# A change to a kernel

A Trainium2 kernel in Tile. Each change is traced through the code before it is run; then its result is given, and at the end why.

## The inputs

From the reference program:

~~~python
D_MODEL = 1024
BATCH = 1
SEQ = 1024
DEPTH = 1
NSA_HEADS = 8
NSA_KV_GROUPS = 2
NSA_HPG = NSA_HEADS // NSA_KV_GROUPS
NSA_HEAD_DIM = 64
NSA_WIDTH = NSA_HEADS * NSA_HEAD_DIM
KV_WIDTH = NSA_KV_GROUPS * NSA_HEAD_DIM
CMP_BLOCK = 32
CMP_STRIDE = 16
CMP_HIDDEN = 128
SEL_BLOCK = 64
SEL_TOPK = 16
WINDOW = 512
Q_BLOCK = 128
S5_GROUP = 16
S5_WIDTH = 512
S5_GROUPS = S5_WIDTH // S5_GROUP
S5_STATE = 64
DT_MIN = 1e-3
DT_MAX = 1e-1
D_FF = 2816
CONV_WIDTH = 3
COLS_Q = NSA_WIDTH
COLS_KV = 6 * KV_WIDTH
COLS_NSA_GATE = 3 * NSA_HEADS
COLS_S5 = S5_WIDTH
COLS_MERGE = 2 * D_MODEL
IN_COLS = COLS_Q + COLS_KV + COLS_NSA_GATE + COLS_S5 + COLS_MERGE
LN_EPS = 1e-5
NEG_INF = -1e30
SEL_FORCE = 1e9
kernel_name = 'hybrid_nsa_s5_convffn_deepnorm_adaln'
_first_inputs = setup_inputs
_narrow_inputs = setup_inputs
~~~

The reference program's inputs, by name, type and shape:

~~~text
x: float32 [1, 1024, 1024]
c: float32 [1, 1024]
w_ada: float32 [1, 1024, 6144]
b_ada: float32 [1, 6144]
w_in: float32 [1, 1024, 3864]
pe_ck: float32 [1, 32, 64]
w_ck1: float32 [1, 32, 64, 128]
w_ck2: float32 [1, 128, 64]
pe_cv: float32 [1, 32, 64]
w_cv1: float32 [1, 32, 64, 128]
w_cv2: float32 [1, 128, 64]
w_nsa_out: float32 [1, 512, 1024]
s5_a_re: float32 [1, 32, 64]
s5_a_im: float32 [1, 32, 64]
s5_b_re: float32 [1, 32, 64, 16]
s5_b_im: float32 [1, 32, 64, 16]
s5_c_re: float32 [1, 32, 16, 64]
s5_c_im: float32 [1, 32, 16, 64]
s5_d: float32 [1, 32, 16]
s5_log_dt: float32 [1, 32]
w_s5_glu: float32 [1, 512, 2048]
w_o: float32 [1, 1024, 1024]
ln1_g: float32 [1, 1024]
ln1_b: float32 [1, 1024]
w_up: float32 [1, 1024, 5632]
conv_w: float32 [1, 3, 5632]
conv_b: float32 [1, 5632]
w_down: float32 [1, 2816, 1024]
ln2_g: float32 [1, 1024]
ln2_b: float32 [1, 1024]
~~~

## The kernel

This version passes the check below. Parts that the changes do not touch are left out, as marked.

~~~python
import math
from contextlib import ExitStack
import concourse.bass as bass
import concourse.tile as tile
from concourse import mybir
from concourse._compat import with_exitstack
from concourse.masks import make_identity
F32 = mybir.dt.float32
F32R = mybir.dt.float32r
I32 = mybir.dt.int32
AF = mybir.ActivationFunctionType
OP = mybir.AluOpType
PSUM = bass.MemoryType.PSUM
P = 128
T = 1024
D = 1024
KD = D // P
NT = T // P
# ... lines 19 to 21 left out
DFF = 2816
NF = DFF // P
NEG = -1.0e30
EPS = 1.0e-5
ALPHA = 2.0 ** 0.25
# ... lines 27 to 33 left out
):
    nc = tc.nc
    V, A, G, TE, SP = nc.vector, nc.scalar, nc.gpsimd, nc.tensor, nc.sync
    cst = ctx.enter_context(tc.tile_pool(name="cst", bufs=1))
    sp = ctx.enter_context(tc.tile_pool(name="sp", bufs=1))
    pp = ctx.enter_context(tc.tile_pool(name="pp", bufs=1, space=PSUM))
    dp = ctx.enter_context(tc.tile_pool(name="dp", bufs=1, space=bass.MemoryType.DRAM))
    def ap(t, off, *dims):
        return bass.AP(tensor=t.tensor, offset=t.offset + off, ap=[list(d) for d in dims])
    def At(shape, dt=F32, name="a"):
        return sp.tile(shape, dt, name=name, tag="A", bufs=4)
    def Bt(shape, dt=F32, name="b"):
        return sp.tile(shape, dt, name=name, tag="B", bufs=20)
    def Ct(shape, dt=F32, name="c"):
        return sp.tile(shape, dt, name=name, tag="C", bufs=4)
    def mm(name="mm"):
        return pp.tile([P, 1024], F32, name=name, tag="mm", bufs=2)
    def ps(shape=(P, 512), name="ps"):
        return pp.tile(list(shape), F32, name=name, tag="ps", bufs=4)
    def st(shape, name, bufs=2, dt=F32):
        return sp.tile(shape, dt, name=name, tag=name, bufs=bufs)
    bc = lambda a, shape: a.to_broadcast(list(shape))
    class Stream:
# ... lines 57 to 59 left out
        def add(self, pieces, shape, eng=None, dest=None, raw_only=False, scale=None):
            self.specs.append((pieces, shape, eng, dest, raw_only, scale))
            return len(self.specs) - 1
        def load(self, upto):
            while self.nl < min(upto, len(self.specs)):
                pieces, shape, eng, dest, _, _ = self.specs[self.nl]
# ... lines 66 to 68 left out
                    r = sp.tile([P] + list(shape), F32, name="wr", tag="wr", bufs=3)
# ... lines 70 to 73 left out
        def split(self, upto):
            while self.ns < min(upto, len(self.specs)):
                i = self.ns
                _, shape, eng, dest, raw_only, scale = self.specs[i]
# ... lines 78 to 103 left out
    W = Stream()
    def colw(w, ncols, c0, n, k0=0, nk=8):
        return ap(w, k0 * P * ncols + c0, [ncols, P], [P * ncols, nk], [1, n])
    def mm3(po, wh, wl, rh, rl, start, stop, skip=False):
        TE.matmul(po, wh, rh, start=start, stop=False, skip_group_check=skip)
        TE.matmul(po, wh, rl, start=False, stop=False, skip_group_check=skip)
        TE.matmul(po, wl, rh, start=False, stop=stop, skip_group_check=skip)
    ident = cst.tile([P, P], F32, name="ident")
# ... lines 112 to 153 left out
        elif kind in "cC":
# ... lines 155 to 158 left out
        for _ in range(n_late(kind, n) if (kind, n) != ("n", 1) else 0):
# ... lines 160 to 198 left out
        V.tensor_scalar(v, var, EPS, None, op0=OP.add)
# ... lines 200 to 203 left out
        V.scalar_tensor_tensor(dst, t, 1.5, dst, op0=OP.add, op1=OP.mult)
# ... lines 205 to 215 left out
    mod = cst.tile([P, 4, 8], F32, name="mod")
# ... lines 217 to 237 left out
    for c0 in range(0, NT, 4):
# ... lines 239 to 314 left out
    bias_t = lambda: sp.tile([P, 2176], F32, name="bias", tag="bias", bufs=1)
# ... lines 316 to 330 left out
        for a, src in enumerate((s5_c_re, s5_c_im)):
# ... lines 332 to 376 left out
        V.tensor_scalar(nn, nn, MAGIC, None, op0=OP.subtract)
# ... lines 378 to 383 left out
        V.tensor_scalar(q, nn, 0.25, MAGIC, op0=OP.mult, op1=OP.add)
        V.tensor_scalar(q, q, MAGIC, None, op0=OP.subtract)
        V.scalar_tensor_tensor(q, q, -4.0, nn, op0=OP.mult, op1=OP.add)
        V.tensor_mul(z, q, q)
        V.tensor_scalar(nn, z, 2.5, None, op0=OP.is_gt)
        V.scalar_tensor_tensor(nn, z, 0.5, nn, op0=OP.is_lt, op1=OP.subtract)
        V.scalar_tensor_tensor(q, z, 1.0, q, op0=OP.is_equal, op1=OP.mult)
# ... lines 391 to 394 left out
        V.scalar_tensor_tensor(a1, a1, 1.0, ang, op0=OP.add, op1=OP.mult)
# ... lines 396 to 398 left out
        V.tensor_scalar(a2, a2, 1.0, None, op0=OP.add)
# ... lines 400 to 478 left out
    x1_d = dp.tile([T, D], F32, name="x1_d")
# ... lines 480 to 518 left out
    def s5_steps():
# ... lines 520 to 561 left out
        E = ret.pop()
        for q4 in range(4):
# ... lines 564 to 623 left out
            e0, e1 = E[:, 0], E[:, 1]
# ... lines 625 to 643 left out
            X = Bt([P, 2, 4, P], name="s5X")
# ... lines 645 to 650 left out
            Sc = E = e0 = e1 = None
            yield 2.9
            for g2 in range(2):
                pr = slice(64 * g2, 64 * g2 + 64)
                V.tensor_sub(X[0:64, g2, :, N2], r0[pr, 0, :, N1], r0[pr, 1, :, N1])
                V.tensor_add(X[64:128, g2, :, N2], r1[pr, 0, :, N1], r1[pr, 1, :, N1])
                yield 2.3
            r0 = r1 = None
            if q4 < 3:
                yield from S["make_E"](q4 + 1, ret)
                E = ret.pop()
            else:
                yield None
            Y = Bt([P, 8, 2, 4, 16], name="s5Y")
            for sh in range(2):
                py = ps(name="s5py")
                for s2 in range(2):
                    s = 2 * sh + s2
                    o = 256 * s2
                    for g2 in range(2):
                        c0 = slice(o + P * g2, o + P * g2 + P)
                        TE.matmul(py[:, c0], U[:, g2, s], Tt[:, g2, s], start=(s2 == 0 and g2 == 0), stop=False,
                                  skip_group_check=True)
                        TE.matmul(py[:, c0], X[:, g2, s], S["VB"][:, g2, s], start=False, stop=True, skip_group_check=True)
                pyr = py.rearrange("p (s g j h) -> p s g j h", s=2, g=2, j=8)
                for g2 in range(2):
                    for s2 in range(2):
                        A.activation(Y[:, :, g2, 2 * sh + s2], pyr[:, s2, g2], AF.Gelu_apprx_tanh)
            A.dma_start(ap(ys_d, q4 * 1024, [4096, P], [1, 1024]), Y.rearrange("p j g s h -> p (j g s h)"))
            U = Tt = X = Y = py = pyr = None
    S5_US, N_HAND = 6.0, 18
    block, debt = [0], [0.0]
    def s5_block(budget):
        debt[0] = max(debt[0] - budget, -budget)
        while debt[0] < 0:
            t = next(s5, 0)
            if t == 0:
                break
            if t is None:
# ... lines 690 to 694 left out
    def gemmT(p, wh, wl, rh, rl, K):
        for h in range(2):
            if h:
                s5_block(S5_US)
            c0 = slice(512 * h, 512 * h + 512)
            for k in range(K):
                mm3(p[:, c0], wh[:, k], wl[:, k], rh(k)[:, c0], rl(k)[:, c0], k == 0, k == K - 1)
    def late(v, k, hold={}):
# ... lines 703 to 705 left out
        if k < KD - 1:
            return
        acc = hold.pop(v)
# ... lines 709 to 713 left out
        SP.dma_start(br, ap(b_ada, v * D, [0, 1], [1, D]))
        for h in range(2):
            p = ps(name="grow")
            TE.matmul(p[0:1], ones[:, 0:1], acc[:, 512 * h:512 * h + 512], start=True, stop=True)
            V.tensor_add(br[:, 512 * h:512 * h + 512], br[:, 512 * h:512 * h + 512], p[0:1])
        SP.dma_start(gr_d[gi:gi + 1], br)
    sgs = {}
    def z_gate(m):
        wh, wl = W.get(zm_i[m])
# ... lines 723 to 727 left out
        gemmT(sgs[m], wh, wl, hH, hL, KD)
    late_n = [0]
    def late_steps(kind, n):
        for _ in range(n_late(kind, n)):
            late(*lateada[late_n[0]])
            late_n[0] += 1
    def z_out(m):
        sg = Bt([P, 1024], name="sg")
        A.activation(sg, sgs.pop(m), AF.Tanh, scale=0.5)
# ... lines 737 to 740 left out
    def raw_kv(a):
        pe = pe_ck if a == 0 else pe_cv
        per = Bt([32, 2, 64], name="per")
        SP.dma_start(per, ap(pe, 0, [64, 32], [0, 2], [1, 64]))
        wh, wl = W.get(kc_i[a])
        p = mm("kc")
        gemmT(p, wh, wl, hH, hL, KD)
        pt = ps(name="pet")
        TE.transpose(pt[:, 0:32], per.rearrange("p a d -> p (a d)"), ident[0:32, 0:32])
        peT = Bt([P, 32], name="peT")
        V.tensor_copy(peT, pt[:, 0:32])
        R = [Bt([P, 8, 2, 64], name="cR") for _ in range(2)]
        for g in range(2):
            raw = p[64 * g:64 * g + 64].rearrange("p (m r) -> p r m", r=16)
            for par in range(2):
                o = slice(64 * par, 64 * par + 64)
# ... lines 757 to 762 left out
        for ab in range(2):
            for q in range(2):
                t = Bt([P, 4, 2, P], F32R, name="cRs")
                src = R[ab][:, 4 * q:4 * q + 4].rearrange("p r g m -> p r (g m)")
                A.activation(t[:, :, 0], src, AF.Copy)
                V.tensor_sub(t[:, :, 1], src, t[:, :, 0].bitcast(F32))
                Rs[a].append(t)
    ph_ = {}
    def compress_mm(a, ab):
        if ab == 0:
            ph_[a] = ps((P, 256), name="ph")
        w1h, w1l = W.get(ck1_i[a, ab])
# ... lines 775 to 779 left out
    def compress(a):
        compress_mm(a, 1)
        ph = ph_.pop(a)
        w2 = w_ck2 if a == 0 else w_cv2
        w2r = Bt([P, 64], name="w2r")
        SP.dma_start(w2r, ap(w2, 0, [64, P], [1, 64]))
        Rs[a] = None
        hx, hy = Bt([P, 2, P], name="chx"), Bt([P, P], name="chy")
        A.activation(hx[:, 0], ph[:, 128:256], AF.Copy)
        V.tensor_add(hx[:, 0], ph[:, 0:128], hx[:, 0])
        A.activation(hx[:, 1], hx[:, 0], AF.Tanh, scale=0.5)
        V.scalar_tensor_tensor(hy, hx[:, 1], 1.0, hx[:, 0], op0=OP.add, op1=OP.mult)
        V.tensor_scalar(hy, hy, 0.5, None, op0=OP.mult)
        hh, hl = Bt([P, P], F32R, name="chh"), Bt([P, P], F32R, name="chl")
        A.activation(hh, hy, AF.Copy)
        V.tensor_sub(hl, hy, hh.bitcast(F32))
        w2h, w2l = Bt([P, 2, 64], F32R, name="w2h"), Bt([P, 2, 64], F32R, name="w2l")
        for d in range(2):
            A.activation(w2h[:, d], w2r, AF.Copy)
            V.tensor_sub(w2l[:, d], w2r, w2h[:, d].bitcast(F32))
        if a == 0:
            pk = ps((P, P), name="pkc")
            mm3(pk, w2h.rearrange("p a d -> p (a d)"), w2l.rearrange("p a d -> p (a d)"), hh, hl, True, True)
            pk3 = pk.rearrange("p (g n) -> p g n", g=2)
            for g in range(2):
                A.activation(KH[0, g][:, 0:64], pk3[:, g], AF.Copy)
                V.tensor_sub(KL[0, g][:, 0:64], pk3[:, g], KH[0, g][:, 0:64].bitcast(F32))
        else:
            pv = ps((P, P), name="pvc")
            for g in range(2):
                s = slice(64 * g, 64 * g + 64)
                mm3(pv[0:64, s], hh[:, s], hl[:, s], w2h[:, 0], w2l[:, 0], True, True, skip=True)
            pv3 = pv[0:64].rearrange("p (g d) -> p g d", g=2)
            A.activation(vcs[0:64, :, 0:64], pv3, AF.Copy)
            V.tensor_sub(vcs[0:64, :, 64:128], pv3, vcs[0:64, :, 0:64].bitcast(F32))
    Vs = []
    gate = cst.tile([P, NT, 24], F32, name="gate")
    any_c = cst.tile([P, 1], F32, name="any_c")
    G.memset(any_c, 1.0)
    G.affine_select(any_c, any_c, pattern=[[0, 1]], compare_op=OP.is_ge, fill=0.0, base=-31, channel_multiplier=1)
    def values(th):
        Vs.extend(Bt([P, 2, 2, 2, P], F32R, name="Vs") for _ in range(2))
        pn = [ps((P, 280), name="pn") for _ in range(4)]
        for kk, (k0, nk) in enumerate(((0, 3), (3, 3), (6, 2))):
            wh, wl = W.get(nat_i[th, kk])
            for k2 in range(nk):
                k = k0 + k2
                for i4 in range(4):
                    c0 = slice(P * (4 * th + i4), P * (4 * th + i4) + P)
                    TE.matmul(pn[i4], hH(k)[:, c0], wh[:, k2], start=(k == 0), stop=False)
                    TE.matmul(pn[i4], hH(k)[:, c0], wl[:, k2], start=False, stop=False)
                    TE.matmul(pn[i4], hL(k)[:, c0], wh[:, k2], start=False, stop=(k == 7))
        for i4 in range(4):
            i = 4 * th + i4
            v = Vs[i // 2][:, i % 2]
            src = pn[i4][:, 0:256].rearrange("p (s g d) -> p s g d", s=2, g=2)
            A.activation(v[:, :, :, 0:64], src, AF.Copy)
            V.tensor_sub(v[:, :, :, 64:128], src, v[:, :, :, 0:64].bitcast(F32))
            A.activation(gate[:, i], pn[i4][:, 256:280], AF.Tanh, scale=0.5)
        gs = gate[:, 4 * th:4 * th + 4]
        V.tensor_scalar(gs, gs, 0.5, 0.5, op0=OP.mult, op1=OP.add)
        if th == 0:
            V.tensor_scalar(gate[:, 0, 0:24:3], gate[:, 0, 0:24:3], any_c, None, op0=OP.mult)
    KH, KL = {}, {}
    Q = {}
    def keys(b):
        wh, wl = W.get(kq_i["k", b])
        p = mm("kT")
        gemmT(p, wh, wl, hH, hL, KD)
        for g in range(2):
            if b == 0:
                KH[b, g], KL[b, g] = Ct([P, 1088], F32R, name="kh"), Ct([P, 1088], F32R, name="kl")
                kh, kl = KH[b, g][:, 64:], KL[b, g][:, 64:]
            else:
                kh, kl = KH[b, g], KL[b, g] = Bt([P, 1024], F32R, name="kh"), Bt([P, 1024], F32R, name="kl")
            src = p[64 * g:64 * g + 64]
            own, oth = slice(64 * g, 64 * g + 64), slice(64 - 64 * g, 128 - 64 * g)
            A.activation(kh[own], src, AF.Copy)
            A.activation(kh[oth], src, AF.Copy)
            V.tensor_sub(kl[own], src, kh[own].bitcast(F32))
            V.tensor_sub(kl[oth], src, kh[own].bitcast(F32))
    def queries(m):
        wh, wl = W.get(kq_i["q", m])
        p = mm("qT")
        gemmT(p, wh, wl, hH, hL, KD)
        for hh in range(2):
            q = Bt([P, 1024], F32R, name="q")
            own, oth = slice(64 * hh, 64 * hh + 64), slice(64 - 64 * hh, 128 - 64 * hh)
            sc = 0.125 * 2.0 ** (2 * m + hh)
            A.activation(q[own], p[own], AF.Copy, scale=sc)
# ... lines 870 to 872 left out
    with tc.manual_schedule(engines={V.engine, A.engine, G.engine, TE.engine}):
# ... lines 874 to 881 left out
    assert next(s5, 0) == 0
# ... lines 883 to 887 left out
    W.over_raw = False
# ... lines 889 to 894 left out
    G.tensor_scalar(bias0, bias0, 0.5, 1.0, op0=OP.mult, op1=OP.mult)
    sel_ = lambda a, pat, base, cm: G.affine_select(a, a, pattern=pat, compare_op=OP.is_ge, fill=NEG, base=base,
# ... lines 897 to 905 left out
    def stage1(hp, i, res):
# ... lines 907 to 912 left out
        joint = i < NT - 1
        if (hp, i) in EARLY:
            ts = [Bt([P, 1024], name="Pm") for _ in range(i + 1)]
# ... lines 916 to 921 left out
        ng = st([P, 2, 3], "ng", 3)
        dn = st([P, 2, 3], "dn", 3)
        fc = st([P, 2, 3], "fc", 3)
# ... lines 925 to 927 left out
        for ii in range(2):
# ... lines 929 to 931 left out
            def cmp_min(pc):
                V.tensor_tensor_reduce(Pm[ii][:, CC:CC + 64], pc, bt[:, BCM + 64 * i:BCM + 64 * i + 64], scale=sl,
                                       scalar=3.0e38, op0=OP.add, op1=OP.min, accum_out=ng[:, ii, 0:1])
            p = mm("Ss")
            b0, o = (0, 64) if joint else (64, 0)
            for c0 in range(0, ns + o, 512):
                c1 = min(ns + o, c0 + 512)
                TE.matmul(p[:, c0:c1], lq, KC0[:, b0 + c0:b0 + c1], start=True, stop=False)
                TE.matmul(p[:, c0:c1], lq, KC1[:, b0 + c0:b0 + c1], start=False, stop=True)
            V.tensor_tensor_reduce(Pm[ii][:, 0:ns], p[:, o:o + ns], bt[:, 1024 - ns:1024], scale=sl, scalar=3.0e38,
                                   op0=OP.add, op1=OP.min, accum_out=ng[:, ii, 1:2])
            if joint:
                cmp_min(p[:, 0:64])
            yield
            p = mm("Sw")
            for c0 in range(0, nw, 512):
                c1 = min(nw, c0 + 512)
                TE.matmul(p[:, c0:c1], lq, KH[1, g][:, k0 + c0:k0 + c1], start=True, stop=False, skip_group_check=True)
                TE.matmul(p[:, c0:c1], lq, KL[1, g][:, k0 + c0:k0 + c1], start=False, stop=True, skip_group_check=True)
# ... lines 951 to 953 left out
            V.tensor_tensor_reduce(Pm[ii][:, CW:CW + nw], p[:, 0:nw], bt[:, BW + 640 - nw:BW + 640], scale=sl,
                                   scalar=3.0e38, op0=OP.add, op1=OP.min, accum_out=ng[:, ii, 2:3])
# ... lines 956 to 958 left out
            for br, c0, n in rng:
                A.activation(Pm[ii][:, c0:c0 + n], Pm[ii][:, c0:c0 + n], AF.Exp, bias=ng[:, ii, br:br + 1], scale=-1.0,
                             accum_out=dn[:, ii, br:br + 1])
            V.reciprocal(fc[:, ii], dn[:, ii])
# ... lines 963 to 965 left out
            yield
# ... lines 967 to 969 left out
    def stage2(hp, i, res):
# ... lines 971 to 975 left out
        items.append((CC, vcs[:, g]))
        if i % 2 == 0:
            accs[hp] = ps(name="oacc")
        acc = accs[hp]
        a0 = 256 * (i % 2)
        def flush(gr, ptile, first, last):
            nmm = 2 * len(gr)
            n = 0
            for hl in range(2):
                for w, (_, vt) in enumerate(gr):
                    n += 1
                    TE.matmul(acc[:, a0:a0 + 256], vt, ptile[:, hl, 256 * w:256 * w + 256],
                              start=(first and n == 1), stop=(last and n == nmm), skip_group_check=True)
        pend = []
        for gi in range(0, len(items), 2):
            gr = items[gi:gi + 2]
            p = ps(name="pT")
            wt = 256 * len(gr)
            for w, (c0, _) in enumerate(gr):
                for e in range(2):
                    o = 256 * w + P * e
                    TE.transpose(p[:, o:o + P], Pm[e][:, c0:c0 + P], ident)
            pt = Ptr[:, pt_n[0] % 4]
            pt_n[0] += 1
            A.activation(pt[:, 0, 0:wt], p[:, 0:wt], AF.Copy)
            V.tensor_sub(pt[:, 1, 0:wt], p[:, 0:wt], pt[:, 0, 0:wt].bitcast(F32))
            if len(pend) == 2:
                flush(*pend.pop(0), False)
            pend.append((gr, pt, gi == 0))
            yield
        while pend:
            flush(*pend.pop(0), len(pend) == 0)
        if i % 2 == 1:
# ... lines 1009 to 1012 left out
            tmp = sp.tile([64, 512], F32, name="otmp", tag="misc", bufs=2)
            A.activation(tmp, acc[64:128], AF.Copy)
# ... lines 1015 to 1018 left out
        if i == IORD[hp][-1]:
# ... lines 1020 to 1023 left out
            oT.pop((hp, "y"))
            Q[2 * hp] = Q[2 * hp + 1] = None
    def merge(a, na, b, nb):
        da = db = 0
        while da < na or db < nb:
            if db >= nb or (da < na and da * nb <= db * na):
                next(a, None)
                da += 1
            else:
                next(b, None)
                db += 1
        for _ in a:
            pass
        for _ in b:
            pass
    yr, yT = {}, []
    def load_y(kt):
        yr[kt] = Bt([P, 8, P], name="yr")
        for b in range(2):
            SP.dma_start(yr[kt][:, :, 64 * b:64 * b + 64],
                         ap(ys_d, (2 * (kt % 2) + b) * 1024 + (kt // 2) * 64, [4096, P], [128, 8], [1, 64]))
    def make_yT(kt):
        yh, yl = (Ct if kt < 2 else Bt)([P, 1024], F32R, name="yh"), Bt([P, 1024], F32R, name="yl")
        for jh in range(2):
            p = ps(name="pyT")
            for j4 in range(4):
                j = 4 * jh + j4
                TE.transpose(p[:, P * j4:P * j4 + P], yr[kt][:, j], ident)
            src = p.rearrange("p (j c) -> p j c", j=4)
            dst = lambda t: t.rearrange("p (c j) -> p j c", j=8)[:, 4 * jh:4 * jh + 4]
            A.activation(dst(yh), src, AF.Copy)
            V.tensor_sub(dst(yl), src, dst(yh).bitcast(F32))
        yr.pop(kt)
        yT.append((yh, yl))
    units = [(hp, i) for hp in range(NH // 2) for i in IORD[hp]]
    res = [dict() for _ in units]
    for n in range(AHEAD):
        for _ in stage1(*units[n], res[n]):
# ... lines 1062 to 1066 left out
    for n, u in enumerate(units):
# ... lines 1068 to 1071 left out
        else:
            for _ in s2:
                pass
        res[n].clear()
# ... lines 1076 to 1080 left out
    KH = KL = Q = Vs = Ptr = None
    def brow(dst, src, off):
        SP.dma_start(dst, ap(src, off, [0, P], [1, D]))
    b1, g1b = bias_t(), Bt([P, 1024], name="g1b")
    l1g, l1b = b1[:, 0:1024], b1[:, 1024:2048]
    brow(g1b, gr_d, 0)
    V.tensor_scalar(g1b, g1b, 0.5, None, op0=OP.mult)
    brow(l1g, ln1_g, 0)
    brow(l1b, ln1_b, 0)
    W.scales[0] = g1b
    mixF = [At([P, 8, 512], name="mixF") for _ in range(2)]
    sgs = {}
    def load_sg(d):
        if d < KD:
            ga, gb = Bt([P, 1024], name="ga"), Bt([P, 1024], name="gb")
            SP.dma_start(ga, zm_d[d])
            SP.dma_start(gb, zm_d[8 + d])
            sgs[d] = (ga, gb)
    def split_mix(i, khs=(0, 1)):
        for kh in khs:
            ms = Bt([P, 2, 4, P], F32R, "ms")
            src = mixF[i // 4][:, 4 * kh:4 * kh + 4, P * (i % 4):P * (i % 4) + P]
            A.activation(ms[:, 0], src, AF.Copy)
            G.tensor_sub(ms[:, 1], src, ms[:, 0].bitcast(F32))
            mss.setdefault(i, []).append(ms)
    mss = {}
    load_sg(0)
    wo = []
    for d in range(KD):
        ga, gb = sgs.pop(d)
        wa = W.get(p3_i[d][0])
# ... lines 1112 to 1115 left out
        wb = W.get(p3_i[d][1])
        load_sg(d + 1)
        V.scalar_tensor_tensor(ga, ga, 1.0, pa, op0=OP.add, op1=OP.mult)
        s2 = Ct([P, 1024], name="s2")
        for h in range(2):
            c0 = slice(512 * h, 512 * h + 512)
            pg = ps(name="zg2")
            for k in range(4):
                mm3(pg, wb[0][:, k], wb[1][:, k], yT[k][0][:, c0], yT[k][1][:, c0], k == 0, k == 3)
            A.activation(s2[:, c0], pg, AF.Tanh, scale=0.5)
            V.scalar_tensor_tensor(s2[:, c0], s2[:, c0], 1.0, pz[:, c0], op0=OP.add, op1=OP.mult)
            V.scalar_tensor_tensor(s2[:, c0], gb[:, c0], 1.0, s2[:, c0], op0=OP.add, op1=OP.mult)
            V.scalar_tensor_tensor(mixF[h][:, d], s2[:, c0], 0.5, ga[:, c0], op0=OP.mult, op1=OP.add)
        if 2 <= d < 6:
            wo.append(W.get(wo_i[d - 2]))
        if d == 5:
            split_mix(0, (0,))
    oT = yT = None
    wo += [W.get(i) for i in wo_i[4:]]
    h2s, ops, y0 = {}, {}, []
    OPA = (3, 5, 6, 7)
    def operand(j):
        if j in OPA:
            t = At([P, 2, 4, 512], F32R, "h2a")
# ... lines 1140 to 1146 stand in the diff
            if t is not None:
                pass
# ... lines 1149 to 1196 stand in the diff
            set_operand(j, q, a, b, op, V, V, c0, c1, a if j != 2 else None)
    def ln_scale(src):
        m = st([P, 2], "lnm")
        rs = st([P, 1], "lnr")
        nm = st([P, 1], "lnn")
        stats(m, src)
        rsqrt(rs, m[:, 1:2], 1)
        V.scalar_tensor_tensor(nm, m[:, 0:1], -1.0, rs, op0=OP.mult, op1=OP.mult)
        return m, rs, nm
    def ln_affine(dst, src, gm, bt):
        mv_ = st([P, 2], "lnm")
        rs = st([P, 1], "lnr")
        stats(mv_, src)
        V.scalar_tensor_tensor(dst, src, mv_[:, 0:1], gm, op0=OP.subtract, op1=OP.mult)
        rsqrt(rs, mv_[:, 1:2], 1)
        V.scalar_tensor_tensor(dst, dst, rs, bt, op0=OP.mult, op1=OP.add)
    def normalize(dst, src, split=False):
        m, rs, nm = ln_scale(src)
        if split:
# ... lines 1216 to 1221 stand in the diff
        if tag == "B":
            return Bt([P, 2, 4, P], F32R, name=name)
        return sp.tile([P, 2, 4, P], F32R, name=name, tag=tag, bufs=2)
    lo, hi = slice(0, 512), slice(512, 1024)
    f32 = lambda t: t.bitcast(F32)
    class Pair:
        def __init__(self, f):
            self.f, self.w, self.bank, self.taken, self.t, self.cv = f, {}, {}, set(), None, {}
            self.e = V if f < 2 else G
            self.c1 = W.get(up_i[f][0], ahead=1 if f < 2 else 3, split=1)
        def low(self):
            self.c0 = W.get(up_i[self.f][1], ahead=1 if self.f < 1 else 3, split=1)
        def plain(self, es):
            w = self.w
            if 1 in es:
                self.t12 = wtile("wh", "uh"), wtile("wl", "ul")
            h, l = self.t12
            for e in es:
                src = self.c1[:, 4:8] if e else self.c0[:, 0:4]
                A.activation(h[:, e], src, AF.Copy)
# ... lines 1242 to 1263 stand in the diff
            self.less_hi(es)
            self.less_lo(es)
        def cross_add(self):
            self.us1 = sp.tile([P, 4, P], F32, name="us1", tag="misc", bufs=2)
            V.tensor_add(self.us1, self.c0[:, 0:4], self.c1[:, 4:8])
        def cross_hl(self):
            t, us1 = wtile("C", "u1"), self.us1
            A.activation(t[:, 0], us1, AF.Copy)
            self.e.tensor_sub(t[:, 1], us1, f32(t[:, 0]))
# ... lines 1273 to 1280 stand in the diff
            A.activation(h, t, AF.Copy)
            self.e.tensor_sub(l, t, f32(h))
            self.w[6], self.w[7] = (h[:, 0], l[:, 0]), (h[:, 1], l[:, 1])
# ... lines 1284 to 1293 stand in the diff
            if bk in "YZ" and "Y" not in self.bank:
                p = mm("up")
                self.bank["Y"], self.bank["Z"] = p[:, 0:512], p[:, 512:]
            elif bk not in self.bank:
                self.bank[bk] = ps(name="up" + bk)
            po = self.bank[bk][:, c]
            wh, wl = self.w[j] if part == 0 else self.w.pop(j)
            for q in range(4):
                h, l = (t[:, c] for t in ops[j][q])
                TE.matmul(po, wh[:, q], h, start=(q == 0 and j not in (3, 4, 7)), stop=False, skip_group_check=True)
                TE.matmul(po, wh[:, q], l, start=False, stop=False, skip_group_check=True)
                TE.matmul(po, wl[:, q], h, start=False, stop=(q == 3), skip_group_check=True)
# ... lines 1306 to 1320 stand in the diff
            m = self.f + NF * e
            A.activation(self.cv[e][:, half], src, AF.Identity, bias=cw[:, 3, m:m + 1], scale=cw[:, 2, m:m + 1])
        def taps(self, e, half, src):
            m, dst, c = self.f + NF * e, self.cv[e], half.start
            for d in (1, 2):
                V.scalar_tensor_tensor(dst[:, c + d:c + 512], src[:, 0:512 - d], cw[:, 2 - d, m:m + 1],
                                       dst[:, c + d:c + 512], op0=OP.mult, op1=OP.add)
        def seam(self, e, src):
            m, dst = self.f + NF * e, self.cv[e]
            for d in (1, 2):
                V.scalar_tensor_tensor(dst[:, 512:512 + d], src[:, 512 - d:512], cw[:, 2 - d, m:m + 1],
                                       dst[:, 512:512 + d], op0=OP.mult, op1=OP.add)
        def value_hi(self):
            t, _ = self.parts()
            Z = self.bank["Z"]
            self.tap0(0, hi, Z)
            V.tensor_sub(t, Z, t)
            self.taps(0, hi, Z)
        def value_lo(self):
            t, _ = self.parts()
            X = self.bank["X"]
            V.tensor_add(X, X, t)
            self.tap0(0, lo, X)
            self.taps(0, lo, X)
            self.seam(0, X)
        def gate_sum(self):
            _, r = self.parts()
            V.tensor_add(r, self.bank["V"], r)
        def gate(self):
            _, r = self.parts()
            Y, g = self.bank["Y"], self.bank["V"]
            V.tensor_add(g, Y, r)
            self.tap0(1, lo, Y)
            self.tap0(1, hi, g)
            self.taps(1, lo, Y)
            self.taps(1, hi, g)
            self.seam(1, Y)
        def out(self):
            cv = self.cv
            A.activation(cv[1], cv[1], AF.Silu)
            G.tensor_mul(cv[0], cv[0], cv[1])
            SP.dma_start(ff_d[self.f], cv[0])
    cw = cst.tile([P, 4, 2 * NF], F32, name="cw")
    for a in range(2):
        crow = sp.tile([88, P], F32, name="crow", tag="misc", bufs=2)
        if a == 0:
            SP.dma_start(crow, ap(conv_w, 0, [P, 88], [1, P]))
        else:
            SP.dma_start(crow[0:44], ap(conv_w, 4 * DFF, [P, 44], [1, P]))
            SP.dma_start(crow[44:88], ap(conv_b, 0, [P, 44], [1, P]))
        p = ps(name="cwp")
        TE.transpose(p[:, 0:88], crow, ident[0:88, 0:88])
# ... lines 1373 to 1415 stand in the diff
        while len(ff_l) < min(n, NF):
            t = Bt([P, 1024], F32R, name="fl")
            SP.dma_start(t.bitcast(F32), ff_d[len(ff_l)])
            ff_l.append(t)
    ff_l = []
    def prep_down(f):
        load_ff(f + 1)
        fh, fl = Bt([P, 1024], F32R, name="fh"), ff_l[f]
        ff_l[f] = None
        A.activation(fh, fl.bitcast(F32), AF.Copy)
        V.tensor_sub(fl, fl.bitcast(F32), fh.bitcast(F32))
        ffs[f] = (fh, fl), W.get(dn_i[f], ahead=2, split=1)
        load_ff(f + 1 + 0)
    def down(p, fs, i, n):
        s = slice(512 * n, 512 * n + 512)
        c0 = slice(P * i, P * i + P)
        for e, f in enumerate(fs):
# ... lines 1433 to 1436 left out
    def out_rows(i):
        f = facc[i]
        if i == NT - 1:
            mv_ = st([P, 2], "lnm")
            rs = st([P, 1], "lnr")
            stats(mv_, f)
            V.scalar_tensor_tensor(f, f, mv_[:, 0:1], l2g, op0=OP.subtract, op1=OP.mult)
            rsqrt(rs, mv_[:, 1:2], 1)
            CUT = (512,)
            for q, (a, b) in enumerate(zip((0,) + CUT, CUT + (1024,))):
                V.scalar_tensor_tensor(f[:, a:b], f[:, a:b], rs, l2b[:, a:b], op0=OP.mult, op1=OP.add)
                (A if q % 2 else SP).dma_start(ap(out, i * P * D + a, [D, P], [1, b - a]), f[:, a:b])
            return
        m, rs, nm = ln_scale(f)
        A.activation(f, f, AF.Identity, bias=nm, scale=rs)
        V.tensor_mul(f[:, 0:512], f[:, 0:512], l2g[:, 0:512])
# ... lines 1453 to 1482 stand in the diff
    y0 = y1 = None
    pairs[1].cross_add()
    pairs[1].cross_hl()
    pairs[1].sums_add()
    pairs[1].sums_hl()
    def step(f):
        pr, last = pairs[f], pairs.pop(f - 1)
        nx = None
        if f < NF - 1:
            nx = pairs[f + 1] = Pair(f + 1)
            nx.low()
        pr.product(2)
        last.gate()
        last.out()
        pr.product(5)
        pr.take(2)
        if nx:
            nx.cross_add()
            nx.less_sub((0, 1))
            nx.cross_hl()
            nx.less_hi((0, 1))
        pr.take(5)
        if nx:
            nx.plain((1, 0))
            nx.sums_add()
        pr.product(1)
        pr.take(1)
        if nx:
            nx.less_lo((0, 1))
        pr.product(4)
        pr.value_hi()
        pr.product(7)
        pr.value_lo()
        pr.product(6)
        pr.gate_sum()
        if nx:
            nx.sums_hl()
        pr.product(3)
    def step1():
        pr, last = pairs[1], pairs.pop(0)
        nx = pairs[2] = Pair(2)
        nx.low()
        pr.product(1, take=False)
        last.value_hi()
        last.value_lo()
        pr.take(1)
        nx.plain((0, 1))
        pr.product(6)
        last.gate_sum()
        last.gate()
        last.out()
        pr.product(7)
        nx.cross_add()
        nx.less_sub((0, 1))
        nx.cross_hl()
        nx.less_hi((0, 1))
        pr.value_hi()
        nx.sums_add()
        nx.less_lo((0, 1))
# ... lines 1542 to 1551 stand in the diff
    brow(g2b, gr_d, D)
    W.scales[1] = g2b
    load_ff(len(DG[0]))
    for f_ in DG[0]:
        prep_down(f_)
    facc = [Ct([P, 1024], name="facc") if i % 4 < 2 else
            sp.tile([P, 1024], F32, name="facc", tag=("wh", "wl")[i % 2], bufs=2) for i in range(NT)]
    for i in range(NT):
        SP.dma_start(facc[i], ap(x1_d, i * P * D, [D, P], [1, D]))
    pr.gate()
    pr.out()
    snaps = None
    b1 = bias_t()
    l2g, l2b = b1[:, 0:1024], b1[:, 1024:2048]
    brow(l2g, ln2_g, 0)
    brow(l2b, ln2_b, 0)
    for g, fs in enumerate(DG):
        nxt = list(DG[g + 1]) if g + 1 < len(DG) else []
        for i in range(NT):
            if nxt:
                prep_down(nxt.pop(0))
            for n in range(2):
                p = ps(name="dn")
                down(p, fs, i, n)
                s = slice(512 * n, 512 * n + 512)
                V.scalar_tensor_tensor(facc[i][:, s], facc[i][:, s], ALPHA if g == 0 else 1.0, p, op0=OP.mult, op1=OP.add)
            if g == len(DG) - 1:
                out_rows(i)
        for f in fs:
            ffs.pop(f)
# ... lines 1582 to 1585 left out
def kernel(**inputs):
# ... lines 1587 to 1593 left out
    for name in _INS:
        a = _np.ascontiguousarray(inputs[name])
        arrays[f"in_{name}_dram"] = a
        args.append(nc.dram_tensor(f"in_{name}_dram", a.shape, _mybir.dt.from_np(a.dtype), kind="ExternalInput").ap())
    for i, (shape, dtype) in enumerate(_OUTS):
        dt = _mybir.dt.from_np(_np.dtype(dtype))
        args.append(nc.dram_tensor(f"out_{i}_dram", shape, dt, kind="ExternalOutput").ap())
# ... lines 1601 to 1605 left out
~~~

## The check

Each version is built for the chip and then run in the instruction-level simulator with its race detector on. The run must end, and the outputs must be finite and agree with the reference within bounds. A version can fail by a data race, a semaphore race, a deadlock, NaN or inf, wrong values, a read of memory that it has not written, or a refusal by the build. The simulator fills memory that was never written with NaN and refuses most reads of bytes that still belong to an earlier tile. Tile gives a tile its slot at its first write; tiles of one tag take their slots in the order in which the code first writes them, while other ready work may be reordered; a deadlock over slots is found when the kernel is built.

## Change 1, to the kernel above

~~~diff
--- before.py
+++ after.py
@@ -1140,7 +1140,6 @@
             ops[j] = [(t[:, 0, q], t[:, 1, q]) for q in range(4)]
         else:
             ops[j] = [(t[:, 0], t[:, 1]) for t in [Bt([P, 2, 512], F32R, "h2b") for _ in range(4)]]
-    sum_n = [0]
     def set_operand(j, q, a, b=None, op=None, e0=None, e1=None, c0=0, c1=512, t=None):
         hi, lo = (t[:, c0:c1] for t in ops[j][q])
         if b is not None:
@@ -1149,48 +1148,43 @@
             elif c1 - c0 == 512:
                 t = sp.tile([P, 512], F32, name="h2s", tag="misc", bufs=2)
             else:
-                sum_n[0] += 1
-                o = 1024 + 256 * (sum_n[0] % 4)
-                t = snaps[:, o:o + 256]
+                t = sp.tile([P, 256], F32, name="h2s", tag="misc", bufs=2)
             e0.tensor_tensor(t, a, b, op=op)
             a = t
         A.activation(hi, a, AF.Copy)
         e1.tensor_sub(lo, a, hi.bitcast(F32))
-    def h2_rows(i0, ni, ys):
+    def h2_rows(i0, ni, ys, q):
         n = P * ni
-        for q in range(4):
-            p = ps(name="h2p")
-            if ni == 4:
-                p1 = ps(name="h2p")
-            for e in range(2):
-                k = q + 4 * e
-                pe = (p, p1)[e] if ni == 4 else p[:, n * e:n * e + n]
-                for i4 in range(ni):
-                    TE.transpose(pe[:, P * i4:P * i4 + P], h2s[i0 + i4][:, P * k:P * k + P], ident)
-                A.activation(ys[q][e], pe, AF.Identity, bias=mod[:, 3, k:k + 1], scale=mod[:, 2, k:k + 1])
-        for i4 in range(ni):
-            h2s.pop(i0 + i4)
-    def h2_first():
-        y0.extend((t[:, 0], t[:, 1]) for t in [Bt([P, 2, 512], name="h2y") for _ in range(4)])
-        h2_rows(0, 4, y0)
-        operand(5)
-        for q in range(4):
-            e0, e1 = (G, G)
-            set_operand(5, q, y0[q][0], y0[q][1], OP.add, e0, e1)
-    def h2_second():
-        operand(3)
-        for q in range(4):
-            set_operand(3, q, y0[q][0], e1=G)
-    y1 = []
-    def h2_next(part):
-        if part == 0:
+        p = ps(name="h2p")
+        if ni == 4:
+            p1 = ps(name="h2p")
+        for e in range(2):
+            k = q + 4 * e
+            pe = (p, p1)[e] if ni == 4 else p[:, n * e:n * e + n]
+            for i4 in range(ni):
+                TE.transpose(pe[:, P * i4:P * i4 + P], h2s[i0 + i4][:, P * k:P * k + P], ident)
+            A.activation(ys[q][e], pe, AF.Identity, bias=mod[:, 3, k:k + 1], scale=mod[:, 2, k:k + 1])
+    y1, part0 = [], []
+    def h2_first(q):
+        if q == 0:
+            y0.extend((t[:, 0], t[:, 1]) for t in [Bt([P, 2, 512], name="h2y") for _ in range(4)])
+        h2_rows(0, 4, y0, q)
+    def h2_next(part, q):
+        if part == 0 and q == 0:
             y1.extend((t[:, 0], t[:, 1]) for t in [Bt([P, 2, 512], name="h2y") for _ in range(4)])
         c = slice(256 * part, 256 * part + 256)
-        h2_rows(4 + 2 * part, 2, [(a[:, c], b[:, c]) for a, b in y1])
-    def h2_sums(j, c0=0, c1=512):
+        h2_rows(4 + 2 * part, 2, [(a[:, c], b[:, c]) for a, b in y1], q)
+    def h2_op(j, q):
         if j not in ops:
             operand(j)
-        for q in range(4):
+        if j == 5:
+            set_operand(5, q, y0[q][0], y0[q][1], OP.add, V, V)
+        else:
+            set_operand(3, q, y0[q][0], e1=V)
+    def h2_sums(j, c0=0, c1=512, qs=range(4)):
+        if j not in ops:
+            operand(j)
+        for q in qs:
             (a11, a12), (a21, a22) = (t[:, c0:c1] for t in y0[q]), (t[:, c0:c1] for t in y1[q])
             a, b, op = {2: (a21, a22, OP.add), 1: (a11, a22, OP.add), 4: (a22, None, None),
                         6: (a21, a11, OP.subtract), 7: (a12, a22, OP.subtract)}[j]
@@ -1216,6 +1210,34 @@
             V.tensor_scalar(dst[:, 0:512], src[:, 0:512], rs, nm, op0=OP.mult, op1=OP.add)
         c0 = 512 if split else 0
         A.activation(dst[:, c0:], src[:, c0:], AF.Identity, bias=nm, scale=rs)
+    def row_norms(hr, xi, p, i, split):
+        s, m = st([P, 4], "lns"), st([P, 4], "lnm4")
+        v, t, rs = st([P, 2], "lnv"), st([P, 2], "lnt"), st([P, 2], "lnr2")
+        def inv_std(k):
+            c = slice(k, k + 1)
+            V.tensor_scalar(v[:, c], s[:, 2 * k + 1:2 * k + 2], 1.0 / D, EPS, op0=OP.mult, op1=OP.add)
+            A.activation(t[:, c], v[:, c], AF.Sqrt)
+            V.reciprocal(rs[:, c], t[:, c])
+            V.tensor_mul(t[:, c], rs[:, c], rs[:, c])
+            V.scalar_tensor_tensor(t[:, c], t[:, c], -0.5, v[:, c], op0=OP.mult, op1=OP.mult)
+            V.scalar_tensor_tensor(rs[:, c], t[:, c], 1.5, rs[:, c], op0=OP.add, op1=OP.mult)
+        V.scalar_tensor_tensor(hr, xi, ALPHA, p, op0=OP.mult, op1=OP.add, accum_out=s[:, 0:1])
+        V.tensor_scalar(m[:, 0:1], s[:, 0:1], -1.0 / D, None, op0=OP.mult)
+        A.activation(p, hr, AF.Square, bias=m[:, 0:1], accum_out=s[:, 1:2])
+        V.scalar_tensor_tensor(xi, hr, m[:, 0:1], l1g, op0=OP.add, op1=OP.mult)
+        yield
+        inv_std(0)
+        V.scalar_tensor_tensor(xi, xi, rs[:, 0:1], l1b, op0=OP.mult, op1=OP.add, accum_out=s[:, 2:3])
+        V.tensor_scalar(m[:, 1:2], s[:, 2:3], -1.0 / D, None, op0=OP.mult)
+        SP.dma_start(ap(x1_d, i * P * D, [D, P], [1, D]), xi)
+        A.activation(hr, xi, AF.Square, bias=m[:, 1:2], accum_out=s[:, 3:4])
+        yield
+        inv_std(1)
+        V.tensor_mul(m[:, 2:3], m[:, 1:2], rs[:, 1:2])
+        if split:
+            V.tensor_scalar(hr[:, 0:512], xi[:, 0:512], rs[:, 1:2], m[:, 2:3], op0=OP.mult, op1=OP.add)
+        c0 = 512 if split else 0
+        A.activation(hr[:, c0:], xi[:, c0:], AF.Identity, bias=m[:, 2:3], scale=rs[:, 1:2])
     def wtile(tag, name):
         if tag == "C":
             return Ct([P, 2, 4, P], F32R, name=name)
@@ -1242,22 +1264,26 @@
                 self.e.tensor_sub(l[:, e], src, f32(h[:, e]))
                 w[5 if e else 2] = h[:, e], l[:, e]
         def less_sub(self, es):
+            if self.f < 2:
+                t = sp.tile([P, 4, P], F32, name="ush", tag="misc", bufs=2)
+                self.us = {e: t for e in es}
+            elif 0 in es:
+                self.us = Bt([P, 2, 4, P], name="us")
             if 0 in es:
-                self.us = Bt([P, 2, 4, P], name="us")
                 self.t34 = wtile("C", "uh"), wtile("B", "ul")
             for e in es:
                 src = self.c0 if e else self.c1
-                V.tensor_sub(self.us[:, e], src[:, 4 * e:4 * e + 4], src[:, 4 - 4 * e:8 - 4 * e])
+                V.tensor_sub(self.us[e] if self.f < 2 else self.us[:, e], src[:, 4 * e:4 * e + 4], src[:, 4 - 4 * e:8 - 4 * e])
         def less_hi(self, es):
             v = slice(None) if len(es) == 2 else es[0]
-            A.activation(self.t34[0][:, v], self.us[:, v], AF.Copy)
+            A.activation(self.t34[0][:, v], self.us[v] if self.f < 2 else self.us[:, v], AF.Copy)
         def less_lo(self, es):
             h, l = self.t34
             v = slice(None) if len(es) == 2 else es[0]
-            V.tensor_sub(l[:, v], self.us[:, v], f32(h[:, v]))
+            V.tensor_sub(l[:, v], self.us[v] if self.f < 2 else self.us[:, v], f32(h[:, v]))
             for e in es:
                 self.w[3 + e] = h[:, e], l[:, e]
-            if 1 in es:
+            if self.f < 2 or 1 in es:
                 self.us = None
         def less(self, es):
             self.less_sub(es)
@@ -1273,8 +1299,12 @@
             self.w[1] = t[:, 0], t[:, 1]
             self.us1 = None
         def sums_add(self):
-            self.us2 = Bt([P, 2, 4, P], name="us")
-            V.tensor_add(self.us2.rearrange("p a k c -> p (a k) c"), self.c0, self.c1)
+            if self.f < 2:
+                V.tensor_add(self.c0, self.c0, self.c1)
+                self.us2 = self.c0.rearrange("p (a k) c -> p a k c", a=2)
+            else:
+                self.us2 = Bt([P, 2, 4, P], name="us")
+                V.tensor_add(self.us2.rearrange("p a k c -> p (a k) c"), self.c0, self.c1)
             self.c0 = self.c1 = None
         def sums_hl(self):
             h, l, t = wtile("wh", "uh"), wtile("wl", "ul"), self.us2
@@ -1284,10 +1314,7 @@
             self.us2 = None
         def parts(self):
             o = 1024 * (self.f % 2)
-            if self.t is None:
-                self.t = (sp.tile([P, 512], F32, name="upt", tag="misc", bufs=2) if self.f == 1 else
-                          snaps[:, o:o + 512])
-            return self.t, snaps[:, o + 512:o + 1024]
+            return snaps[:, o:o + 512], snaps[:, o + 512:o + 1024]
         def product(self, j, part=None, take=True):
             c = slice(0, 512) if part is None else slice(256 * part, 256 * part + 256)
             bk = "Z" if j in (2, 4) else "Y" if j in (3, 5) else "X" if j in (1, 7) else "V"
@@ -1306,15 +1333,21 @@
             if take and self.f < 2 and j in (1, 2, 5):
                 self.take(j, c)
         def take(self, j, c=slice(0, 512)):
+            po = self.bank["Z" if j == 2 else "Y" if j == 5 else "X"][:, c]
+            first = j != 1 and 7 - j not in self.taken
+            if first and self.f < 2:
+                self.t = part0[0][:, 512 * self.f:512 * self.f + 512]
+                A.activation(self.t, po, AF.Copy)
+                self.taken.add(j)
+                return
             t, r = self.parts()
-            po = self.bank["Z" if j == 2 else "Y" if j == 5 else "X"][:, c]
             if j == 1:
                 V.tensor_sub(r, po, t)
-            elif 7 - j in self.taken:
-                V.tensor_add(t[:, c], po, t[:, c])
+            elif first:
+                A.activation(t[:, c], po, AF.Copy)
+                self.taken.add(j)
             else:
-                A.activation(t[:, c], po, AF.Copy)
-            self.taken.add(j)
+                V.tensor_add(t[:, c], po, (t if self.t is None else self.t)[:, c])
         def tap0(self, e, half, src):
             if e not in self.cv:
                 self.cv[e] = Bt([P, 1024], name="cv")
@@ -1373,43 +1406,78 @@
         V.tensor_copy(cw[:, 2 * a:2 * a + 2], p[:, 0:88].rearrange("p (a b) -> p a b", a=2))
     split_mix(0, (1,))
     pairs = {}
-    for i in range(NT):
-        half, i4 = i // 4, i % 4
+    def row(i, fill, late):
         xi = Bt([P, 1024], name="xi")
         SP.dma_start(xi, ap(x, i * P * D, [D, P], [1, D]))
         p = mm("wo")
-        c0 = slice(P * i4, P * i4 + P)
-        for kh, ms in enumerate(mss.pop(i)):
-            for k4 in range(4):
-                k = 4 * kh + k4
-                for n in range(2):
-                    s = slice(512 * n, 512 * n + 512)
-                    TE.matmul(p[:, s], ms[:, 0, k4], wo[k][0][:, s], start=(k == 0), stop=False)
-                    TE.matmul(p[:, s], ms[:, 0, k4], wo[k][1][:, s], start=False, stop=False)
-                    TE.matmul(p[:, s], ms[:, 1, k4], wo[k][0][:, s], start=False, stop=(k == KD - 1))
-        if i + 1 < NT:
-            split_mix(i + 1)
-        hr = (Ct if i < 6 else Bt)([P, 1024], name="hr")
-        V.scalar_tensor_tensor(hr, xi, ALPHA, p, op0=OP.mult, op1=OP.add)
-        ln_affine(xi, hr, l1g, l1b)
-        SP.dma_start(ap(x1_d, i * P * D, [D, P], [1, D]), xi)
-        normalize(hr, xi, i == NT - 1)
+        msl = mss.pop(i)
+        for k in range(KD):
+            ms, k4 = msl[k // 4], k % 4
+            for n in range(2):
+                s = slice(512 * n, 512 * n + 512)
+                TE.matmul(p[:, s], ms[:, 0, k4], wo[k][0][:, s], start=(k == 0), stop=False)
+                TE.matmul(p[:, s], ms[:, 0, k4], wo[k][1][:, s], start=False, stop=False)
+                TE.matmul(p[:, s], ms[:, 1, k4], wo[k][0][:, s], start=False, stop=(k == KD - 1))
+            if k % 2:
+                for g in fill[k // 2]:
+                    g()
+        ms = None
+        msl.clear()
+        if i == NT - 1:
+            wo.clear()
+        hr = (Ct if i < 4 or i in (5, 6) else Bt)([P, 1024], name="hr")
         h2s[i] = hr
-        if i == 4:
-            h2_first()
-        if i == 6:
-            h2_second()
-            h2_next(0)
-            for f in range(2):
-                pairs[f] = Pair(f)
-                pairs[f].plain((1,))
-                pairs[f].less((0,))
-                if f == 0:
-                    pairs[f].low()
-                    pairs[f].plain((0,))
-                    pairs[f].less((1,))
+        steps = row_norms(hr, xi, p, i, i == NT - 1)
+        for l in late:
+            next(steps, None)
+            for g in l:
+                g()
+    g1b = W.scales[0] = snaps = None
+    none = [[]] * 4
+    for i in range(4):
+        row(i, none, [[lambda: split_mix(i + 1)], [], []])
+    hand = tc.manual_schedule(engines={V.engine, A.engine, G.engine, TE.engine})
+    hand.__enter__()
+    mixs = lambda i: [[lambda: split_mix(i + 1, (0,))], [lambda: split_mix(i + 1, (1,))]] if i + 1 < NT else [[], []]
+    do = lambda f, *a: lambda: f(*a)
+    def drop(i0, i1):
+        for i in range(i0, i1):
+            h2s.pop(i)
+    def first_weights(f, step):
+        if step == 0:
+            pairs[f] = Pair(f)
+        elif step == 1:
+            pairs[f].plain((1,))
+        elif step == 2:
+            pairs[f].low()
+            pairs[f].plain((0,))
+        elif step == 3:
+            pairs[f].less((1,))
+        elif step == 5:
+            pairs[f].product(5, take=False)
+        elif step == 6:
+            pairs[f].take(5)
+        elif step == 7:
+            pairs[f].less((0,))
+        elif step == 4:
+            pairs[f].cross_add()
+            pairs[f].cross_hl()
+            pairs[f].sums_add()
+    row(4, mixs(4) + [[], []], [[], [], []])
+    m_ = mixs(5)
+    row(5, [m_[0] + [do(h2_first, 0)], m_[1] + [do(h2_first, 1)], [do(h2_first, 2)], [do(h2_first, 3), do(drop, 0, 4)]],
+        [[do(h2_op, 5, 0), do(h2_op, 5, 1)], [do(h2_op, 5, 2)], [do(h2_op, 5, 3)]])
+    row(6, mixs(6) + [[], []],
+        [[do(h2_op, 3, 0), do(h2_op, 3, 1)], [do(h2_op, 3, 2)], [do(h2_op, 3, 3), do(first_weights, 0, 0),
+                                                          do(first_weights, 0, 1)]])
+    part0.append(Bt([P, 1024], name="upt0"))
+    row(7, [[do(first_weights, 0, 7)], [do(first_weights, 0, 2), do(first_weights, 1, 0)],
+            [do(h2_next, 0, 0), do(h2_next, 0, 1), do(first_weights, 0, 3)],
+            [do(h2_next, 0, 2), do(h2_next, 0, 3), do(drop, 4, 6), do(first_weights, 0, 4),
+             do(first_weights, 1, 1)]],
+        [[do(first_weights, 0, 5), do(first_weights, 1, 5), do(first_weights, 1, 7)],
+         [do(first_weights, 0, 6), do(first_weights, 1, 6), do(h2_sums, 2, 0, 256, (0, 1))], [do(h2_sums, 2, 0, 256, (2, 3))]])
     mixF = wo = None
-    g1b = W.scales[0] = None
     snaps = bias_t()
     ffs = {}
     def load_ff(n):
@@ -1453,30 +1521,31 @@
         G.tensor_mul(f[:, 512:], f[:, 512:], l2g[:, 512:])
         G.tensor_add(f, f, l2b)
         SP.dma_start(ap(out, i * P * D, [D, P], [1, D]), f)
+    h2_sums(4, 0, 256)
     for f in range(2):
-        for j in (5, 3):
-            pairs[f].product(j)
-    for j in (2, 4):
-        h2_sums(j, 0, 256)
+        pairs[f].product(3)
     for j in (2, 4):
         pairs[0].product(j, 0)
-    h2_next(1)
-    for j in (2, 4):
-        h2_sums(j, 256, 512)
+    for q in range(4):
+        h2_next(1, q)
+    drop(6, 8)
+    for q in range(4):
+        h2_sums(2, 256, 512, (q,))
+        h2_sums(4, 256, 512, (q,))
     for j in (2, 4):
         pairs[0].product(j, 1)
-    pairs[0].cross_add()
-    pairs[0].cross_hl()
-    pairs[0].sums_add()
+    pairs[1].low()
+    pairs[1].plain((0,))
+    pairs[1].product(2)
+    for f in range(2):
+        pairs[f].t = None
+    part0.clear()
     pairs[0].sums_hl()
     h2_sums(6)
-    pairs[1].low()
-    pairs[1].plain((0,))
+    pairs[0].product(6)
     pairs[1].less((1,))
-    pairs[1].product(2)
-    pairs[0].product(6)
+    pairs[1].product(4)
     h2_sums(1)
-    pairs[1].product(4)
     pairs[0].product(1)
     h2_sums(7)
     pairs[0].product(7)
@@ -1542,10 +1611,10 @@
         pr.value_lo()
         pr.gate_sum()
         nx.sums_hl()
-    with tc.manual_schedule(engines={V.engine, A.engine, G.engine, TE.engine}):
-        step1()
-        for f in range(2, NF):
-            step(f)
+    step1()
+    for f in range(2, NF):
+        step(f)
+    hand.__exit__(None, None, None)
     pr = pairs.pop(NF - 1)
     ops.clear()
     g2b = Bt([P, 1024], name="g2b")
~~~

### Trace

**Step 1. The hunks.**
- `set_operand`: the 256-wide sum moves from `snaps` to a `misc` tile (bufs=2).
- `h2_rows`, `h2_first`, `h2_next` become per-`q`; `h2_op` builds operands 5 and 3 (tag A) on V.
- `row_norms`: a generator with new small `st` tags and `accum_out`; it writes junk into PSUM `p` and into `hr`.
- `less_*`: for f<2 `us` is one `misc` tile.
- `sums_add`: for f<2 it runs in place in `c0`.
- `parts`/`take`: the first take for f<2 goes to `part0` (tag B).
- `row`: fillers between matmuls; `hr` is C for rows 0-3, 5, 6 and B for rows 4, 7; the manual schedule opens at row 4.
- Tail: products, sums and weight steps are reordered; the manual schedule closes after `step(NF-1)`.

**Step 2. Does `row_norms` compute the two norms?** `s0` = Σhr, `m0` = −mean, `s1` = Σ(hr+m0)². Then `xi=(hr+m0)*l1g`, and `xi*rs0+l1b`. In `inv_std`, v = s/D+EPS, rs = 1/sqrt(v), t = −0.5·rs²·v, rs = (t+1.5)·rs. That is one Newton step, which tightens the loose Sqrt table. The second pass repeats this on `xi`, with `m2=m1*rs1` and `hr=xi*rs1+m2`. Every `late` has three entries, so three `next` calls reach the last line. Column `m[:,3]` is never read. Both accumulating V ops have op1=add and at most one PSUM tensor input. The ACT write to `p` is fp32, a 4-byte dtype, as PSUM requires. It follows V's read of the same tile, and Tile tracks that write-after-read.

**Step 3. Are the `ms` halves present?** Row 0 has half 0 from d==5 and half 1 from `split_mix(0,(1,))`. Rows 0-3 split i+1 in `late[0]`. Rows 4, 5, 6 split 5, 6, 7 at k=1 and k=3. Each `mss.pop(i)` finds two tiles in order.

**Step 4. Tag mm, 2 slots, now in program order.** `first_weights(0,5)` takes the slot row 6 left. `first_weights(1,5)` needs row 7's slot. The last accessor of row 7's `p` is the Square, issued in the first `next`, before `late[0]`. The release depends on accessors, so PE waits on an earlier ACT instruction and no cycle forms.

**Step 5. PSUM bits.** The Trainium skill, "PSUM — Partial Sum Buffer", states that ACT writes leave the written-bits alone and that a first matmul clears them for its own bank only. `product(5)` has start at q=0 on Y. Nothing starts in Y before `product(3)`, which therefore accumulates. On Z the order is 2/part 0, 4/part 0, 2/part 1, 4/part 1. The second start clears bits only after part 0 is complete, and the data stays.

**Step 6. Who writes `part0` and `snaps` before reads?**
- `take(5)` with the full slice copies 512 columns into `part0[0][:,512f:512f+512]` and sets taken={5}.
- `take(2,c)` finds 7−2=5 taken and writes `snaps` t[:,c] = Z + `self.t`[:,c]. That covers 0:256 and 256:512 for pair 0, and 0:512 for pair 1.
- `take(1)` reads t after those writes.
- For f≥2, `take(2)` copies and `take(5)` adds with `self.t is None`.
- `snaps` needs the single `bias` slot. Its first write comes after row 7's last read of `l1b`, and `parts()` is not called while `snaps` is None, since the early branch returns.

**Step 7. Weight steps for pair 0.** The order is Pair and `plain((1,))` in row 6, then `less((0,))` at k=1, `low` and `plain((0,))` at k=3, `less((1,))` at k=5, and cross with `sums_add` at k=7. Every reader of the original `c0` comes before the in-place add. `self.us[v]` always gets one `e` for f<2. The raw tiles are pair-0 `c1`, pair-0 `c0` and pair-1 `c1`, three against `wr` bufs=3. Pair-1 `c0` can take the slot `sums_add` frees, though pair-0 `c0` stays until `sums_hl`. `W.get` and its look-ahead are left out. SP is outside the manual set.

**Step 8. Tags wh/wl, misc.** The two `t12` fill both slots. `pairs[0].sums_hl()` comes after `product(2,1)`, which ends pair 0's use. `pairs[1].sums_hl()` follows `pairs[1].product(2)`. Each `misc` tile is written and read out within one call sequence, so two slots suffice.

**Step 9. Tag C, 4 slots.** hr0-3 are last read by `h2_first(3)` at row 5, k=7, ahead of hr5's first write. Then hr5, hr6, pair-0 `uh` and pair-0 `u1` make four. Pair-1 `uh` arrives in `late[0]`, after `h2_next(0,3)` finished hr5. The count holds at four.

**Step 10. Tag A, 4 slots.** The placement of `wo` is left out. If it holds two slots, operand 5 needs `mixF[0]`, which is done after `split_mix(3)`. Operand 3 needs `mixF[1]`, which is done at row 6, k=3, before `h2_op(3,0)` in `late[0]`. Operands 6 and 7 come after row 7's matmuls.

**Step 11. Can tag B, 20 slots, overflow?**
- Row 7, k=5, taking up to 8 slots for `wo`: 8 + y0 4 + ms 2 + xi + hr4 + ul0 = 17, plus y1[0], y1[1] = 19.
- At k=7 the matmuls that free `wo` and `ms` precede y1[2], y1[3] in order.
- At `h2_sums(4,0,256)`: y0 4, y1 4, ops2 4, ops4 4, ul0, ul1, part0, hr7 = 20. xi7 is free after the final activation and its store, both issued earlier.
- Then hr7, ul0 and part0 are released. ul1 goes after `pairs[1].product(4)`, which now stands before `h2_sums(1)`: 16 + ops1 4 = 20.
- Both peaks fit exactly with the printed tiles.

**Step 12. In-place sums on y.** Operand 2 uses a temporary, and both its parts are done before 6 overwrites a21. Operand 6 reads a11 before 1 overwrites it. Operands 5 and 3 were built in rows 5 and 6, before any overwrite. `h2_sums(2,0,256)` reads only y1 columns 0:256, written in row 7's fill. Columns 256:512 are read after `h2_next(1,q)`.

**Step 13. Space.** The growth is five tiny tags, and the total cannot be formed from the printed lines.

**Step 14. Weighing.** No fault is certain. The possible ones, in rank, are a slot deadlock under the longer manual schedule, since tag B has no margin, and then a build refusal over the accumulating V ops or the small tags. The riskiest new access is the first write of operand 1 at 20 live B tiles. It is closed by `pairs[1].product(4)`, which frees ul1. The version is expected to pass.

Verdict before the run: it passes the check (chance of passing: 70 in 100).

### Result

The version passed the check. It also gave the right result on a Trainium2 chip.

## Why change 1 passed

A near version deadlocked:

~~~text
DeadlockException: Deadlock detected!
Tile wr_8880 (needed by I-8881, InstDMACopy from kernel.py::71) is waiting for a slot of tag 'wr' (without tag= or offset=, a tile's tag is its name) of pool 'sp' (bufs=3); all of that tag's slots are held by wr_8582, wr_8876, wr_8878.
Tile h2b_8946 (needed by I-8957, InstActivation from kernel.py::1154) is waiting for a slot of tag 'B' of pool 'sp' (bufs=20); all of that tag's slots are held by h2b_8708, h2b_8709, h2b_8710, h2b_8711, h2b_8738, h2b_8739, h2b_8740, h2b_8741, h2b_8943, h2b_8944, h2b_8945, h2y_8312, h2y_8313, h2y_8314, h2y_8315, h2y_8596, h2y_8597, h2y_8598, h2y_8599, upt0_8546.
[cut]
~~~

From that version to this one:

~~~diff
--- before.py
+++ after.py
@@ -1315,7 +1315,5 @@
         def parts(self):
             o = 1024 * (self.f % 2)
-            if self.t is None:
-                self.t = part0[0][:, o // 2:o // 2 + 512] if self.f < 2 else snaps[:, o:o + 512]
-            return self.t, None if snaps is None else snaps[:, o + 512:o + 1024]
+            return snaps[:, o:o + 512], snaps[:, o + 512:o + 1024]
         def product(self, j, part=None, take=True):
             c = slice(0, 512) if part is None else slice(256 * part, 256 * part + 256)
@@ -1336,13 +1334,19 @@
                 self.take(j, c)
         def take(self, j, c=slice(0, 512)):
+            po = self.bank["Z" if j == 2 else "Y" if j == 5 else "X"][:, c]
+            first = j != 1 and 7 - j not in self.taken
+            if first and self.f < 2:
+                self.t = part0[0][:, 512 * self.f:512 * self.f + 512]
+                A.activation(self.t, po, AF.Copy)
+                self.taken.add(j)
+                return
             t, r = self.parts()
-            po = self.bank["Z" if j == 2 else "Y" if j == 5 else "X"][:, c]
             if j == 1:
                 V.tensor_sub(r, po, t)
-            elif 7 - j in self.taken:
-                V.tensor_add(t[:, c], po, t[:, c])
+            elif first:
+                A.activation(t[:, c], po, AF.Copy)
+                self.taken.add(j)
             else:
-                A.activation(t[:, c], po, AF.Copy)
-            self.taken.add(j)
+                V.tensor_add(t[:, c], po, (t if self.t is None else self.t)[:, c])
         def tap0(self, e, half, src):
             if e not in self.cv:
@@ -1534,4 +1538,7 @@
     pairs[1].plain((0,))
     pairs[1].product(2)
+    for f in range(2):
+        pairs[f].t = None
+    part0.clear()
     pairs[0].sums_hl()
     h2_sums(6)
@@ -1543,5 +1550,4 @@
     h2_sums(7)
     pairs[0].product(7)
-    part0.clear()
     y0 = y1 = None
     pairs[1].cross_add()
~~~

The tightest place is tag B, `bufs=20`. The message shows the deciding rule at work: a tile keeps its slot until its last access, and a first write waits for a free slot.

Here `part0` (`upt0`) is short-lived. `take(2)` reads it through `self.t` and writes the sum to `t` from `parts()`, always `snaps`. Its last read is the take inside `pairs[1].product(2)`. At `h2_sums(1)` the count is y0 4, y1 4, operand 2 4, operand 4 4 and operand 1 4, which is 20.

In the near version `parts()` returned `part0` as `t` for f<2, so `take(1)` and `value_hi` still read it. The message lists 11 `h2b`, 8 `h2y` and `upt0_8546`, 20 in all, with `h2b_8946` waiting. That is the fourth tile of operand 1: only operands 2, 4 and 1 lie outside `OPA`, and they are made in that order, four `h2b` each. `take(1)` needs `product(1)`, which needs that tile. Operands 2 and 4 serve every later pair, and y0, y1 are still needed by `h2_sums(7)`, so no slot can come free. The `wr_8880` wait is likely downstream; the message is cut. The build found the deadlock, so no program existed. The present version was also right on a chip.

The trace in hindsight. The forecast was right. Step 11 decided it: the recount at `h2_sums(1)`, 16 + 4 = 20, holds only with `part0` released, which step 6 supports by showing `take(2)` writing into `snaps`. 

Step 14 named `pairs[1].product(4)` freeing ul1 as the closing line. That release is needed but not enough; the near version kept that order and still deadlocked on `part0`. Steps 7, 10 and the row 7 count in step 11 rested on left-out lines (`W.get`, the placement of `wo`). The result settles the slot doubt under the longer manual schedule, the accumulating V ops and the space.

To carry over. When a change parks a partial result in a tile of a shared tag that is already near its `bufs`, find that tile's last read and recount the live tiles at the peak. Check that some held tile's last reader does not depend on the tile that waits for the slot.
